# A change to a kernel

A Trainium2 kernel in raw Bass. Each change is traced through the code before it is run; then its result is given, and at the end why.

## The inputs

From the reference program:

~~~python
D_MODEL = 1024
BATCH = 1
SEQ = 1024
DEPTH = 1
DEC_BATCH = 8
DEC_SEQ = 1
PAST_LEN = 1024
PAGE_SIZE = 128
GLA_HEADS = 4
GLA_DK = D_MODEL // 16
GLA_DV = D_MODEL // 8
GLA_RANK = 16
GLA_TAU = 16.0
GLA_CHUNK = 16
DIFF_HEADS = 4
DIFF_HEAD_DIM = D_MODEL // 16
DIFF_V_DIM = 2 * DIFF_HEAD_DIM
Q_BLOCK = 128
GLA_QK = GLA_HEADS * GLA_DK
GLA_V = GLA_HEADS * GLA_DV
DIFF_QK = DIFF_HEADS * 2 * DIFF_HEAD_DIM
DIFF_V = DIFF_HEADS * DIFF_V_DIM
D_IN = 2 * GLA_QK + 2 * GLA_V + GLA_RANK + 2 * DIFF_QK + DIFF_V
D_MIX = GLA_V + DIFF_V
N_GROUPS = 4
EXPERTS_PER_GROUP = 4
N_EXPERTS = N_GROUPS * EXPERTS_PER_GROUP
EXPERT_FF = D_MODEL // 4
TOP_K_IN_GROUP = 2
EPS = 1e-6
kernel_name = 'hymba_gla_diffattn_hier_moe_step'
_drawn_inputs = setup_inputs
def setup_inputs(seed: int = 0) -> dict:
    key = jax.random.key(seed)
    ks = jax.random.split(key, 32)
    n_pages = PAST_LEN // PAGE_SIZE
    n_used = DEC_BATCH * n_pages
    n_pool = n_used + max(1, n_used // 4)
    def nrm(k, shape, scale):
        return jax.random.normal(k, shape, jnp.float32) * scale
    return {
        'x_prompt': nrm(ks[0], (BATCH, SEQ, D_MODEL), 1.0),
        'x_sample': nrm(ks[1], (DEC_BATCH, DEC_SEQ, D_MODEL), 1.0),
        'cache_k': nrm(ks[2], (DEPTH, n_pool, PAGE_SIZE, DIFF_HEADS, 2 * DIFF_HEAD_DIM), 1.0),
        'cache_v': nrm(ks[3], (DEPTH, n_pool, PAGE_SIZE, DIFF_HEADS, DIFF_V_DIM), 1.0),
        'state_gla': nrm(ks[4], (DEPTH, DEC_BATCH, GLA_HEADS, GLA_DK, GLA_DV), 1.0),
        'page_table': jax.random.permutation(ks[5], n_pool)[:n_used].reshape(DEC_BATCH, n_pages).astype(jnp.int32),
        'norm1_g': 1.0 + nrm(ks[6], (DEPTH, D_MODEL), 0.05),
        'w_in': nrm(ks[7], (DEPTH, D_MODEL, D_IN), D_MODEL ** -0.5),
        'w_a2': nrm(ks[8], (DEPTH, GLA_RANK, GLA_QK), GLA_RANK ** -0.5),
        'b_a': nrm(ks[9], (DEPTH, GLA_QK), 0.1),
        'gla_norm_g': 1.0 + nrm(ks[10], (DEPTH, GLA_DV), 0.05),
        'lambda_q1': nrm(ks[11], (DEPTH, DIFF_HEAD_DIM), 0.1),
        'lambda_k1': nrm(ks[12], (DEPTH, DIFF_HEAD_DIM), 0.1),
        'lambda_q2': nrm(ks[13], (DEPTH, DIFF_HEAD_DIM), 0.1),
        'lambda_k2': nrm(ks[14], (DEPTH, DIFF_HEAD_DIM), 0.1),
        'diff_norm_g': 1.0 + nrm(ks[15], (DEPTH, DIFF_V_DIM), 0.05),
        'w_out': nrm(ks[16], (DEPTH, D_MIX, D_MODEL), D_MIX ** -0.5),
        'norm2_g': 1.0 + nrm(ks[17], (DEPTH, D_MODEL), 0.05),
        'w_router_g': nrm(ks[18], (DEPTH, D_MODEL, N_GROUPS), D_MODEL ** -0.5),
        'b_router_g': nrm(ks[19], (DEPTH, N_GROUPS), 0.01),
        'w_router_e': nrm(ks[20], (DEPTH, N_GROUPS, D_MODEL, EXPERTS_PER_GROUP), D_MODEL ** -0.5),
        'b_router_e': nrm(ks[21], (DEPTH, N_GROUPS, EXPERTS_PER_GROUP), 0.01),
        'w_gate': nrm(ks[22], (DEPTH, N_EXPERTS, D_MODEL, EXPERT_FF), D_MODEL ** -0.5),
        'w_up': nrm(ks[23], (DEPTH, N_EXPERTS, D_MODEL, EXPERT_FF), D_MODEL ** -0.5),
        'w_down': nrm(ks[24], (DEPTH, N_EXPERTS, EXPERT_FF, D_MODEL), EXPERT_FF ** -0.5),
        'norm_f_g': 1.0 + nrm(ks[25], (D_MODEL,), 0.05),
    }
def setup_inputs(seed=0):
    import zlib
    import numpy as np
    out = dict(_drawn_inputs(seed))
    spreads = {}
    factors = {'b_router_g': 4.384, 'b_router_e': 5.61}
    for name, (base, spread) in spreads.items():
        noise = np.random.default_rng([zlib.crc32(name.encode()), seed]).standard_normal(out[name].shape)
        drawn = base * np.exp(spread * noise) if base else spread * noise
        out[name] = __import__('jax').numpy.asarray(drawn.astype(out[name].dtype))
    for name, factor in factors.items():
        out[name] = (out[name] * factor).astype(out[name].dtype)
    return out
~~~

## The kernel

This version passes the check below. Parts that the changes do not touch are left out, as marked.

~~~python
import math
from contextlib import ExitStack
import concourse.bass as bass
from concourse import mybir
F32 = mybir.dt.float32
F16 = mybir.dt.float16
I32 = mybir.dt.int32
ALU = mybir.AluOpType
ACT = mybir.ActivationFunctionType
AX = mybir.AxisListType.X
P = 128
D = 1024
KC = D // P
SEQ = 1024
NB = 8
T = SEQ + NB
NT = SEQ // P
H = 4
DK, DV = 64, 128
# ... lines 20 to 23 left out
CH = 344
# ... lines 25 to 30 left out
SC = 64.0
ISC2 = 1.0 / (SC * SC)
EPS = 1e-6
# ... lines 34 to 37 left out
DQ, GQK, CODE, GV, GR, DKG, DVG = range(7)
GROUPS = [("T", 1552, 512), ("T", 0, 512), ("T", 1536, RANK), ("N", 512, 512), ("N", 1024, 512),
          ("T", 2064, 512), ("N", 2576, 512)]
HALVES = []
for g, (_, c0, w) in enumerate(GROUPS):
# ... lines 43 to 51 left out
    for g, (kind, _, w) in enumerate(GROUPS):
# ... lines 53 to 59 left out
UNITS = proj_units()
UNIT_AT = {u: i for i, u in enumerate(UNITS)}
UNITS_TO = [sum(1 for u in UNITS if u[0] <= g) for g in range(len(GROUPS))]
DEC = {n: i + 1 for i, n in enumerate(("max", "exp_in", "sums", "masked", "new_in", "out1", "out2", "weights",
                                       "normed"))}
DEC_AT = 4
# ... lines 66 to 79 left out
    bank, nth, had = [], [], [0] * PB
    for u, (g, t, _) in enumerate(UNITS):
# ... lines 82 to 86 left out
BANK, NTH = unit_banks()
def build(nc, I, O):
    ctx = ExitStack()
    with ctx:
# ... lines 91 to 94 left out
        ps = ctx.enter_context(nc.psum_tensor("ps", [P, 8, 512], F32))
        hT_reg = sb("hT_reg", [P, 8 * T])
        mix_reg = sb("mix_reg", [P, 8 * T])
        w_reg = sb("w_reg", [P, 2 * 2048 + 2 * 4096])
# ... lines 99 to 104 left out
        stage = [w_reg[:, 2048 * s:2048 * (s + 1)] for s in range(2)]
# ... lines 106 to 144 left out
        junk = sb("junk", [P, D])
        ss = sb("ss", [P, 40])
        rst = sb("rst", [P, 40])
# ... lines 148 to 162 left out
        rinv = sb("rinv", [P, 3, H, 2])
# ... lines 164 to 187 left out
        zer16 = sb("zer16", [P, P], F16)
        identb = sb("identb", [P, P], F16)
        maskb = sb("maskb", [P, P], F16)
        xr = hT_reg[:, 0:2048].rearrange("p (s d) -> p s d", s=2)
        h2 = hT_reg[:, 2048:4096].rearrange("p (s d) -> p s d", s=2)
# ... lines 193 to 200 stand in the diff
        br = sb("br", [P, NG + NE])
        lg = sb("lg", [P, 9, NG + NE])
        gates = sb("gates", [P, 2, 9])
# ... lines 204 to 211 left out
        mst = [w_reg[:, 6144 * i:6144 * (i + 1)] for i in range(2)]
        gate = [kv[:, t // 4, 512 * (t % 4):512 * (t % 4) + 512] if t < NT else junk[:, 512:1024]
                for t in range(NT + 1)]
        f16 = lambda ap: ap.bitcast(F16)
# ... lines 216 to 219 left out
        egh, egl, euh, eul = [[f16(gu[i][j]).rearrange("p (k f) -> p k f", k=KC) for i in range(2)]
                              for j in range(4)]
        edh, edl = [[f16(gu[i][j]).rearrange("p (k f) -> p k f", k=2) for i in range(2)] for j in (4, 5)]
        xg = hT_reg[:, 0:4096].bitcast(F16).rearrange("p (s g c) -> p s g c", s=2, g=2)
        xT = hT_reg[:, 4096:4096 + 2 * KC * CAP].bitcast(F16).rearrange("p (s l k t) -> p s l k t", s=2, l=2, k=KC)
        yb = kv
        eg = junk[:, 0:2 * CAP]
        hid = junk[:, 2 * CAP:4 * CAP]
        hidh = gt[:, 0, 0:2 * CAP].bitcast(F16).rearrange("p (s f t) -> p s f t", s=2, f=2)
        hidl = gt[:, 1, 0:2 * CAP].bitcast(F16).rearrange("p (s f t) -> p s f t", s=2, f=2)
# ... lines 230 to 233 left out
        yg = [(w_reg[:, 2048 * t:2048 * (t + 1)] if t < 6 else mix_reg[:, 2048 * (t - 6):2048 * (t - 5)]).rearrange(
# ... lines 235 to 246 left out
        s_ms = sem("mean_squares")
        s_rs = sem("rstds")
# ... lines 249 to 254 left out
        s_wl = sem("w_lo")
        s_mm = sem("proj_unit")
# ... lines 257 to 300 left out
        s_wTe = sem("probs_transposed_read")
        s_pv = sem("attn_out")
        s_dsq = sem("attn_squares")
# ... lines 304 to 306 left out
        s_wo = [sem(f"w_out_stage{i}") for i in range(2)]
        s_woh = sem("w_out_hi")
        s_wol = sem("w_out_lo")
# ... lines 310 to 364 left out
        qd = nc.dram_tensor("q_scratch", [NB, 512], F32, kind="Internal").ap()
        h2d = nc.dram_tensor("h2_scratch", [T, 2 * D], F16, kind="Internal").ap()
        yd = nc.dram_tensor("y_scratch", [NE * CAP, D], F32, kind="Internal").ap()
        od = nc.dram_tensor("overflow_scratch", [NOV * P, D], F32, kind="Internal").ap()
        ck = I["cache_k"][0].rearrange("n p h e -> n p (h e)")
        cv = I["cache_v"][0].rearrange("n p h e -> n p (h e)")
        n_pool = I["cache_k"].shape[1]
        w_o = I["w_out"][0].rearrange("(k p) n -> p k n", p=P)
        UN = NT * H
# ... lines 374 to 380 stand in the diff
        def score_bank(u, m):
            return 2 * (u % 2) + m if u < 16 else 2 * m
        def scores(u, m):
# ... lines 384 to 386 left out
        REQ = [("d", i) for i in range(NT)] + [("x", t) for t in range(DEC_AT + 1)] + [("dec", 0)] \
            + [("x", t) for t in range(DEC_AT + 1, NT + 1)] \
            + [("f", t) for t in range(NT + 1)]
        def rcol(kind, t):
            if kind == "d":
                return slice(0, P), slice(4 * t, 4 * t + 4)
            if kind == "dec":
                return slice(0, NB), slice(36, 40)
            c = {"x": 0, "f": 16}[kind] + t
            return slice(0, rows(t)), slice(c, c + 1)
# ... lines 397 to 405 left out
        r_m, r_s, r_pt, r_mi, r_m1, r_m2, dd, r_tokv, r_valid = [work(9) for _ in range(9)]
        eg4, r_cand, ohg, r_le, oh1, oh2 = [work(9, 4) for _ in range(6)]
# ... lines 408 to 411 left out
        r_ne, r_oc, r_inc, r_ost = [work(16) for _ in range(4)]
# ... lines 413 to 433 left out
        def w_slot(sl, n):
            g, _, wd, off = HALVES[n]
# ... lines 436 to 449 left out
        def mix_hi(act, n, t, half):
            r = rows(t)
            act.wait_ge(s_mT, n + 1)
            act.activation(mixh[:, 4 * half:4 * half + 4, span(t)],
                           ps[:, 4 + n % 2, 0:4 * r].rearrange("p (k t) -> p k t", k=4),
                           ACT.Copy).then_inc(s_mh, 1)
        def mix_lo(dve, n, t, half):
# ... lines 457 to 459 left out
            dve.tensor_tensor(mixl[:, ks, span(t)],
                              ps[:, 4 + n % 2, 0:4 * r].rearrange("p (k t) -> p k t", k=4),
                              mixh[:, ks, span(t)], ALU.subtract).then_inc(s_ml, 1)
        def attn_hi_on(act, i):
            act.wait_ge(s_mT, MIXED + i + 1)
            act.activation(mixh[:, 4:8, span(i)], ps[:, 6 + i % 2, :].rearrange("p (k t) -> p k t", k=4),
                           ACT.Copy).then_inc(s_mh, 1)
        def attn_lo_on(dve, i):
            dve.wait_ge(s_mh, MIXED + i + 1)
            dve.tensor_tensor(mixl[:, 4:8, span(i)], ps[:, 6 + i % 2, :].rearrange("p (k t) -> p k t", k=4),
                              mixh[:, 4:8, span(i)], ALU.subtract).then_inc(s_ml, 1)
# ... lines 471 to 487 left out
        def _(sp):
            def load_x(t):
                sp.dma_start(xt(t), x_p[t] if t < NT else x_s).then_inc(s_x[X_SEM[t][0]], 16)
            def load_half(n):
                if n >= 2:
                    sp.wait_ge(s_wl, n - 1)
                _, c0, wd, _ = HALVES[n]
# ... lines 495 to 547 left out
            for n in range(HALVES_TO[DKG], HALVES_TO[DVG]):
                load_half(n)
            sp.wait_ge(s_sn, NB)
# ... lines 551 to 558 stand in the diff
                    sp.wait_ge(s_ks, 2)
                else:
                    sp.wait_ge(s_mx, NT + 1)
                for j in range(4):
                    i = NPG * (4 * (k // NPG) + j) + k % NPG
# ... lines 564 to 583 stand in the diff
            for t in range(-2, NT + 1):
                if t + 2 <= NT:
                    if t >= 0:
# ... lines 587 to 622 left out
            def overflow():
                sp.wait_ge(s_ovv, 1)
                for j in range(NOV):
                    sp.dma_start(od[P * j:P * j + P], junk[:]).then_inc(s_ovy, 16)
# ... lines 627 to 646 left out
        def _(pool):
# ... lines 648 to 670 left out
            for t in range(NT + 1):
                r = rows(t)
                pool.wait_ge(s_ms, t + 1)
                pool.tensor_tensor(rst[0:r, t:t + 1], rst[0:r, t:t + 1], neghalf[0:r, 0:1],
                                   ALU.pow).then_inc(s_rs, 1)
# ... lines 676 to 689 left out
            for t in range(NT + 1):
# ... lines 691 to 696 left out
                pool.tensor_tensor(g4, g4, glag[0:r].unsqueeze(1).to_broadcast([r, H, DV]), ALU.mult).then_inc(s_gs, 1)
# ... lines 698 to 700 left out
            pool.wait_ge(s_ms, NT + 2)
            pool.tensor_tensor(rst[:, 0:32], rst[:, 0:32], neghalf[:, 0:32], ALU.pow).then_inc(s_rs, 1)
            pool.wait_ge(s_ms, NT + 3)
            pool.tensor_tensor(rst[0:NB, 32:36], rst[0:NB, 32:36], neghalf[0:NB, 32:36],
                               ALU.pow).then_inc(s_rs, 1)
            def power(kind, t):
                pool.wait_ge(s_ms, NT + 3 + REQ.index((kind, t)) + 1)
                pr, cr = rcol(kind, t)
                pool.tensor_tensor(rst[pr, cr], rst[pr, cr], neghalf[pr, cr], ALU.pow).then_inc(s_rs, 1)
# ... lines 710 to 724 left out
            def split_first(done, s, part):
                dst, src, hi = expert_parts(s, 1)[part]
                pool.tensor_tensor(dst, src, hi, ALU.subtract).then_inc(done, 1)
# ... lines 728 to 779 left out
        def _(act):
# ... lines 781 to 787 left out
            def x_square(t):
# ... lines 789 to 792 left out
                act.activation(junk[0:r, :], xt(t)[0:r], ACT.Square, accum_out=ss[0:r, t:t + 1]).then_inc(s_ss, 1)
            def split_w(n):
                g = HALVES[n][0]
                if g >= 2:
                    act.wait_ge(s_mm, UNITS_TO[g - 2])
                act.wait_ge(s_w[n % 2], 16 * (n // 2 + 1))
                act.activation(w_slot(slot_h, n), w_stage(n), ACT.Copy, scale=SC).then_inc(s_wh, 1)
# ... lines 800 to 802 left out
            def h_hi(t):
                r = rows(t)
                for b in range(2):
                    bank = 4 + 2 * (t % 2) + b
                    act.wait_ge(s_xT, t + 1)
                    act.activation(hTh[:, 4 * b:4 * b + 4, span(t)],
                                   ps[:, bank, 0:4 * r].rearrange("p (k t) -> p k t", k=4),
                                   ACT.Copy).then_inc(s_hh, 1)
            def read_proj(g, blk, j, out, in_, scale, **kw):
                u = UNIT_AT[(g, blk, j)]
                act.wait_ge(s_mm, u + 1)
                return act.activation(out, in_, ACT.Copy, scale=scale, **kw), u
            def read_hi(u):
                g, blk, j = UNITS[u]
                act.wait_ge(s_mm, u + 1)
                act.activation((qdh if g == DQ else kdh)[:, blk, CH * j:CH * (j + 1)], ps[:, BANK[u], 0:CH], ACT.Copy,
                               scale=SC * ISC2).then_inc(s_hi, 1)
            def plain_read(u):
                g, blk, j = UNITS[u]
                act.wait_ge(s_mm, u + 1)
                act.activation(*plain_target(g, blk, j), ACT.Copy,
                               scale=plain_scale(g, blk)).then_inc(s_ev[BANK[u]], 1)
            def plain_reads(g, first=0):
                for u, (gg, _, _) in enumerate(UNITS):
                    if gg == g and u >= first and u % 2 == 0:
                        plain_read(u)
# ... lines 829 to 850 left out
            act.activation(qn, ps[0:NB, 4, :], ACT.Copy, scale=1.0 / SC).then_inc(s_knr, 1)
# ... lines 852 to 861 left out
            act.activation(dsc, dsc, ACT.Exp, scale=DK ** -0.5).then_inc(s_deca, 1)
            squares = [NT + 1]
            def out_square(r, t, h):
                act.wait_ge(s_ss, squares[0])
                act.activation(junk[0:r, 0:DV], gv[0:r, t, DV * h:DV * h + DV], ACT.Square,
                               accum_out=ss[0:r, H * t + h:H * t + h + 1]).then_inc(s_ss, 1)
# ... lines 868 to 872 left out
            def gate_read(t):
                r = rows(t)
                u = UNIT_AT[(GR, t, 0)]
                act.wait_ge(s_mm, u + 1)
# ... lines 877 to 882 left out
                act.activation(gate[t][0:r], ps[0:r, BANK[u], :], ACT.Copy, scale=ISC2).then_inc(s_ev[BANK[u]], 1)
                act.wait_ge(s_ev[BANK[u]], NTH[u])
                link(act.activation(gt[0:r, t % 2], gt[0:r, t % 2], ACT.Ln, bias=1.0))
                act.activation(gt[0:r, t % 2], gt[0:r, t % 2], ACT.Exp, scale=-1.0).then_inc(s_ge, 1)
            for p in range(2):
# ... lines 888 to 894 left out
                for i, buf in enumerate((ea, ek, eb, ed)):
                    act.wait_ge(s_arg, 4 * p + i + 1)
                    act.activation(buf, buf, ACT.Exp, scale=1.0 / TAU).then_inc(s_exp, 1)
                    if i == 1:
                        gate_read(4 * p + 1)
                act.activation(es, bc, ACT.Exp, scale=1.0 / TAU).then_inc(s_exp, 1)
                gate_read(4 * p + 2)
                gate_read(4 * p + 3)
                for c in range(NT + 1):
                    if c < NT:
# ... lines 905 to 908 left out
                        act.activation(kdn[:, n % 2], ps[:, 2, 0:P], ACT.Copy).then_inc(s_kdn, 1)
                    if c >= 1:
                        n = p * NT + c - 1
                        act.wait_ge(s_o, n + 1)
                        act.activation(gv[:, c - 1, 256 * p:256 * p + 256], ps[:, 6 + n % 2, 0:256],
                                       ACT.Copy).then_inc(s_oev, 1)
                    if c >= 2:
                        out_squares(p, c - 2)
                if p == 1:
                    split_group(DKG)
# ... lines 919 to 921 left out
            for i in range(12):
                read_hi(UNIT_AT[(DKG, 0, 0)] + i)
                if i == 2:
                    act.wait_ge(s_ks, 2)
                    act.activation(gv[0:NB, NT, :], ps[0:NB, 4, :], ACT.Copy).then_inc(s_osr, 1)
                    act.wait_ge(s_osr, 1)
                    for h in range(H):
                        out_square(NB, NT, h)
                if 3 <= i:
# ... lines 931 to 939 stand in the diff
                act.wait_ge(s_kn, t + 2)
                if t >= 4:
                    act.wait_ge(s_kout[t % 4], 16 * (t // 4))
                act.activation(knat[0:r, t % 4], ps[0:r, 4 + (t + 1) % 2, :], ACT.Copy,
                               scale=1.0 / SC).then_inc(s_knr, 1)
                act.wait_ge(s_knr, t + 2)
                dst = O["k_prompt"][0, 0, t * P:(t + 1) * P].rearrange("p h e -> p (h e)") if t < NT \
                    else O["k_sample"][0, :, 0].rearrange("b h e -> b (h e)")
# ... lines 948 to 957 stand in the diff
                    n = (i + 1) * P
                    for m in range(2):
                        act.wait_ge(s_nm, 2 * u + m + 1)
                        if u >= 3 and m == 0:
                            act.wait_ge(s_wT, FILL0[u - 2])
                        act.activation(prob[:, u % 3, m, 0:n], scores(u, m), ACT.Exp, scale=DK ** -0.5 * ISC2,
                                       bias=mxn[:, u % 2, m:m + 1],
                                       accum_out=rsum[:, i % 3, h, m:m + 1]).then_inc(s_p, 1)
                if 2 <= u < UN + 2:
                    v = u - 2
                    i = v // H
                    for f in range(fills(v)):
                        w = min(4, i + 1 - 4 * f)
                        act.wait_ge(s_wT, FILL0[v] + f + 1)
                        if v >= 2 and f == 0:
                            act.wait_ge(s_pv, v - 1)
# ... lines 974 to 980 stand in the diff
                if u == 8:
                    act.wait_ge(s_vq, VQ)
# ... lines 983 to 995 stand in the diff
                    attn_hi_on(act, (u - 10) // H)
            for t in range(NT + 2):
                if t <= NT:
                    r = rows(t)
# ... lines 1000 to 1004 left out
                    else:
                        act.wait_ge(s_dsq, UN)
                    act.activation(junk[0:r], x1[0:r, t], ACT.Square, accum_out=ss[0:r, t:t + 1]).then_inc(s_x1q, 1)
# ... lines 1008 to 1011 left out
                    act.activation(h2s[0:r, t % 2, 0:D], h2[0:r, t % 2], ACT.Copy).then_inc(s_h2h, 1)
                if t == DEC_AT:
                    act.wait_ge(s_dcm, 1)
                    act.wait_ge(s_x1q, t + 1)
                    for h in range(H):
                        if h:
                            act.wait_ge(s_deca, 2 + h)
                        act.activation(junk[0:NB, 0:DV], dod[:, DV * h:DV * h + DV], ACT.Square,
                                       accum_out=ss[0:NB, 36 + h:37 + h]).then_inc(s_deca, 1)
                if t == DEC_AT + 2:
                    act.wait_ge(s_mT, MIXED + NT + 1)
                    act.activation(mixh[:, 4:8, SEQ:T], ps[:, 7, 0:4 * NB].rearrange("p (k b) -> p k b", k=4),
                                   ACT.Copy).then_inc(s_mh, 1)
                if t >= 1:
# ... lines 1026 to 1030 left out
                    act.activation(h2T[:, v % 2, 0, :, 0:r], bank16(4)[:, 0:8 * r].rearrange("p (k t) -> p k t", k=KC),
                                   ACT.Copy)
                    act.activation(h2T[:, v % 2, 1, :, 0:r], bank16(5)[:, 0:8 * r].rearrange("p (k t) -> p k t", k=KC),
                                   ACT.Copy).then_inc(s_hTh, 1)
# ... lines 1035 to 1039 left out
            def split_gate_up(s, loaded):
                act.wait_ge(s_mw[s], loaded)
                for dst, src, _ in expert_parts(s, 0)[0:2]:
                    act.activation(dst, src, ACT.Copy, scale=SC).then_inc(s_mh2, 1)
            def split_down(s, loaded):
                act.wait_ge(s_mwd[s], loaded)
                dst, src, _ = expert_parts(s, 0)[2]
                act.activation(dst, src, ACT.Copy, scale=SC).then_inc(s_mhd, 1)
            def read_tokens(s, f, n):
                act.wait_ge(s_eT, n)
                act.activation(xT[:, s, f // 2, 4 * (f % 2):4 * (f % 2) + 4],
                               bank16(0)[:, 0:4 * CAP].rearrange("p (k t) -> p k t", k=4), ACT.Copy).then_inc(s_ea, 1)
            def slot(i, off, e=None):
# ... lines 1053 to 1055 left out
                if e != NE:
                    act.wait_ge(s_gup, at(1, 1))
                    act.activation(eg, ps[:, 2, 0:2 * CAP], ACT.Exp, scale=-ISC2).then_inc(s_sg, 1)
# ... lines 1059 to 1062 left out
                    act.activation(hidh[:, s], hid.rearrange("p (f t) -> p f t", f=2), ACT.Copy).then_inc(s_hh2, 1)
                if e != 0:
# ... lines 1065 to 1069 left out
                    act.activation(yb[0:CAP1, 1 - s, D:D + 512], ps[0:CAP1, 6, :], ACT.Copy, scale=ISC2).then_inc(s_ya, 1)
# ... lines 1071 to 1076 left out
            for s, part, loaded, n, done in ((0, 0, s_mw, 32, s_mh2), (0, 1, s_mw, 32, s_mh2), (0, 2, s_mwd, 16, s_mhd),
                                             (1, 0, s_mw, 32, s_mh2), (1, 1, s_mw, 32, s_mh2)):
                act.wait_ge(loaded[s], n)
                dst, src, _ = expert_parts(s, 0)[part]
                act.activation(dst, src, ACT.Copy, scale=SC)
                act.activation(src, src, ACT.Copy, scale=SC).then_inc(done, 1)
# ... lines 1083 to 1085 left out
            def overflow():
                with act.Fori(0, NOV) as j:
# ... lines 1088 to 1096 left out
                    act.activation(ovxT[:, 0], bank16(0).rearrange("p (k t) -> p k t", k=KC), ACT.Copy).then_inc(s_ova, 1)
                    act.wait_ge(s_ovp, p("gate_up"))
                    act.activation(ove, ps[:, 2, 0:2 * P], ACT.Exp, scale=-ISC2).then_inc(s_ova, 1)
                    act.wait_ge(s_ovv, v("hidden"))
                    act.activation(ovhh, ovhid.rearrange("p (f t) -> p f t", f=2), ACT.Copy).then_inc(s_ova, 1)
                    act.wait_ge(s_ovp, p("down"))
                    act.activation(yb[:, 0, 0:512], ps[:, 4, :], ACT.Copy, scale=ISC2).then_inc(s_ova, 1)
            when_overflow(act, overflow)
            for t in range(NT + 1):
# ... lines 1106 to 1108 left out
                act.activation(gt2[0:rows(t)], x1[0:rows(t), t], ACT.Square,
                               accum_out=ss[0:rows(t), 16 + t:17 + t]).then_inc(s_fs, 1)
        @block.vector
        def _(dve):
# ... lines 1113 to 1128 left out
            def x_mean(t):
                r = rows(t)
                dve.wait_ge(s_ss, t + 1)
                dve.tensor_scalar(rst[0:r, t:t + 1], ss[0:r, t:t + 1], 1.0 / D, EPS, ALU.mult,
                                  ALU.add).then_inc(s_ms, 1)
            def x_norm(t):
                r = rows(t)
                dve.wait_ge(s_rs, t + 1)
                dve.scalar_tensor_tensor(xt(t)[0:r], xt(t)[0:r], rst[0:r, t:t + 1], gbc[0:r, :], ALU.mult,
                                         ALU.mult).then_inc(s_xn, 1)
            def split_w(n):
                dve.wait_ge(s_wh, n + 1)
                dve.scalar_tensor_tensor(w_slot(slot_l, n), w_stage(n), SC, w_slot(slot_h, n), ALU.mult,
                                         ALU.subtract).then_inc(s_wl, 1)
# ... lines 1143 to 1153 left out
            def read_lo(u):
                g, blk, j = UNITS[u]
                hi, lo, n = (qdh, qdl, u) if g == DQ else (kdh, kdl, u - UNIT_AT[(DKG, 0, 0)] + 12)
                cs = slice(CH * j, CH * (j + 1))
# ... lines 1158 to 1160 left out
            def plain_read(u):
                g, blk, j = UNITS[u]
                dve.wait_ge(s_mm, u + 1)
                dve.tensor_scalar(*plain_target(g, blk, j), plain_scale(g, blk), None,
                                  ALU.mult).then_inc(s_ev[BANK[u]], 1)
# ... lines 1166 to 1188 left out
            def plain_reads(g, after=()):
                after = list(after)
                for u, (gg, blk, j) in enumerate(UNITS):
                    if gg != g or u % 2 == 0:
                        continue
                    plain_read(u)
                    for n in after.pop(0) if after else ():
                        page_scores(n)
# ... lines 1197 to 1222 left out
            dve.tensor_tensor(dsc, dsc, dmb[:].rearrange("p (b m) -> p b m", m=8).unsqueeze(2).to_broadcast(
                [P, NB, NPG, 8]), ALU.subtract).then_inc(s_dec, 1)
# ... lines 1225 to 1229 left out
            for p in range(2):
                for j in range(3):
                    cs = slice(CH * j, CH * (j + 1))
# ... lines 1233 to 1246 left out
                dve.tensor_tensor(per_chunk(ea), b3, m0.to_broadcast([P, NT, P]), ALU.subtract).then_inc(s_arg, 1)
                dve.tensor_tensor(k3[:, :, 0:64], m0.to_broadcast([P, NT, 64]), b3[:, :, 0:64], ALU.subtract)
                dve.tensor_tensor(k3[:, :, 64:P], m1.to_broadcast([P, NT, 64]), b3[:, :, 64:P],
                                  ALU.subtract).then_inc(s_arg, 1)
                dve.tensor_tensor(per_chunk(eb), b3[:, :, 64:P], m1.to_broadcast([P, NT, 64]),
                                  ALU.subtract).then_inc(s_arg, 1)
                dve.tensor_tensor(per_chunk(ed), last.to_broadcast([P, NT, P]), b3, ALU.subtract).then_inc(s_arg, 1)
# ... lines 1254 to 1313 left out
            dve.tensor_scalar(rst[:, 0:32], ss[:, 0:32], 1.0 / DV, EPS, ALU.mult, ALU.add).then_inc(s_ms, 1)
# ... lines 1315 to 1329 left out
            def gated(t):
# ... lines 1331 to 1334 left out
                if t == 0:
                    dve.wait_ge(s_rs, NT + 2)
                if t == NT:
                    dve.wait_ge(s_rs, NT + 3)
                for h in range(H):
                    hs = slice(DV * h, DV * h + DV)
                    ins = dve.scalar_tensor_tensor(gt[0:r, t % 2, hs], gv[0:r, t, hs],
                                                   rst[0:r, H * t + h:H * t + h + 1], gate[t][0:r, hs], ALU.mult,
                                                   ALU.mult)
                ins.then_inc(s_mx, 1)
            for i in range(12):
                read_lo(UNIT_AT[(DKG, 0, 0)] + i)
# ... lines 1347 to 1352 left out
                if i == 5:
                    dve.wait_ge(s_ss, NT + 1 + H * (NT + 1))
                    dve.tensor_scalar(rst[0:NB, 32:36], ss[0:NB, 32:36], 1.0 / DV, EPS, ALU.mult,
# ... lines 1356 to 1375 stand in the diff
                    dve.wait_ge(s_qk, 2 * u + ms.stop)
                    if u < 16:
                        sc = ps[:, score_bank(u, 0):score_bank(u, 0) + 2, 0:(u // H + 1) * P]
                    else:
                        sc = scores(u, ms.start)
                    link(dve.tensor_reduce(mxs[:, u % 2, ms], sc, AX, ALU.max))
                    dve.tensor_scalar(mxn[:, u % 2, ms], mxs[:, u % 2, ms], -DK ** -0.5 * ISC2, None,
                                      ALU.mult).then_inc(s_nm, ms.stop - ms.start)
            for u in range(UN + 8):
                if u % H == 3 and 11 <= u:
# ... lines 1386 to 1391 stand in the diff
                    n = (i + 1) * P
                    dve.wait_ge(s_p, 2 * v + 2)
                    link(dve.reciprocal(rinv[:, i % 3, h], rsum[:, i % 3, h]))
                    link(dve.scalar_tensor_tensor(comb[:, 0:1], rinv[:, i % 3, h, 1:2], rsum[:, i % 3, h, 0:1], nlam,
# ... lines 1396 to 1403 stand in the diff
                        ins = dve.tensor_tensor(vmask[:, s].rearrange("p (h v) -> p h v", h=H),
                                                ps[:, 6 + s, :].rearrange("p (h v) -> p h v", h=H),
                                                lhead[:].unsqueeze(2).to_broadcast([P, H, DV]), ALU.mult)
                    ins.then_inc(s_dec, 1)
                if u == 1:
# ... lines 1409 to 1413 left out
                    dve.tensor_tensor(dex[:, 0], pmax, nmax, ALU.subtract)
                    dve.tensor_tensor(dex[:, 1], snew, nmax, ALU.subtract).then_inc(s_dec, 1)
# ... lines 1416 to 1418 left out
                if u == 5:
# ... lines 1420 to 1423 left out
                    link(dve.tensor_tensor(dex, dex, rden.unsqueeze(1).to_broadcast([NB, 2, 8]), ALU.mult))
                    d4 = dex.rearrange("p i (h m) -> p i h m", m=2)
                    dve.tensor_copy(dcw[:, 0], d4[:, 0, :, 0])
# ... lines 1427 to 1436 stand in the diff
                        dve.wait_ge(s_mT, MIXED + i - 1)
                    for h in range(H):
                        hs = slice(DV * h, DV * h + DV)
# ... lines 1440 to 1443 left out
            link(dve.tensor_scalar(wrh[:], wr[:], SC, None, ALU.mult))
            dve.scalar_tensor_tensor(wrl[:], wr[:], SC, wrh[:], ALU.mult, ALU.subtract).then_inc(s_wrs, 1)
            dve.wait_ge(s_g1, 32)
            link(dve.tensor_scalar(gbc[:], gbc[:], SC, None, ALU.mult))
            for t in range(NT + 3):
                if t <= NT:
                    r = rows(t)
                    dve.wait_ge(s_xr[t % 2], 16 * (t // 2 + 1))
                    for half in range(2):
                        cs = slice(512 * half, 512 * half + 512)
                        dve.wait_ge(s_om, 2 * t + half + 1)
                        dve.scalar_tensor_tensor(x1[0:r, t, cs], ps[0:r, 2 * (t % 2) + half, :], ISC2, xr[0:r, t % 2, cs],
                                                 ALU.mult, ALU.add).then_inc(s_x1, 1)
                    dve.wait_ge(s_x1q, t + 1)
                    normed("x", t, D)
                    dve.scalar_tensor_tensor(h2[0:r, t % 2], x1[0:r, t], rst[0:r, t:t + 1], gbc[0:r], ALU.mult,
# ... lines 1460 to 1464 left out
                    dve.tensor_tensor(h2s[0:r, t % 2, D:2 * D], h2[0:r, t % 2], h2s[0:r, t % 2, 0:D],
                                      ALU.subtract).then_inc(s_h2l, 1)
                if t == DEC_AT:
                    dve.wait_ge(s_deca, 2 + H)
                    normed("dec", 0, DV)
# ... lines 1470 to 1474 left out
                if t == DEC_AT + 2:
                    dve.wait_ge(s_mh, MIXED + NT + 1)
                    dve.tensor_tensor(mixl[:, 4:8, SEQ:T], ps[:, 7, 0:4 * NB].rearrange("p (k b) -> p k b", k=4),
                                      mixh[:, 4:8, SEQ:T], ALU.subtract).then_inc(s_ml, 1)
# ... lines 1479 to 1493 left out
            dve.tensor_tensor(eg4, lgg, r_m.unsqueeze(2).to_broadcast([P, 9, 4]), ALU.subtract).then_inc(s_re, 1)
# ... lines 1495 to 1503 left out
            dve.tensor_tensor(dd, r_m2, r_m1, ALU.subtract).then_inc(s_re, 1)
# ... lines 1505 to 1576 left out
            def split_gate_up(s, n):
                for j, (dst, src, hi) in enumerate(expert_parts(s, 1)[0:2]):
                    dve.wait_ge(s_mh2, n + (j + 1))
                    dve.scalar_tensor_tensor(dst, src, SC, hi, ALU.mult, ALU.subtract).then_inc(s_mlo, 1)
            def split_down(s, n):
                dve.wait_ge(s_mhd, n + 1)
                dst, src, hi = expert_parts(s, 1)[2]
                dve.scalar_tensor_tensor(dst, src, SC, hi, ALU.mult, ALU.subtract).then_inc(s_mld, 1)
# ... lines 1585 to 1687 left out
        def _(pe):
# ... lines 1689 to 1702 left out
            def project(g, after=None, only=None):
                kind, _, wd = GROUPS[g]
# ... lines 1705 to 1707 left out
                for (gg, blk, j) in UNITS:
# ... lines 1709 to 1716 left out
                    for k in range(KC):
                        if kind == "T":
                            m = min(P, wd)
                            cs = slice(CH * j, CH * (j + 1))
# ... lines 1721 to 1851 left out
            def between_keys(blk, j):
# ... lines 1853 to 1860 left out
                if i in (6, 9, 11):
                    value_quad((6, 9, 11).index(i))
            project(DKG, after=between_keys)
            for u in range(UNIT_AT[(DKG, 3, 2)] - 3, UNIT_AT[(DKG, 3, 2)] + 1):
# ... lines 1865 to 1867 left out
            def between_values(t, _):
# ... lines 1869 to 1871 left out
            project(DVG, after=between_values)
# ... lines 1873 to 1877 left out
            def product(t):
                r = rows(t)
                pe.wait_ge(s_wol, KC // 2)
                pe.wait_ge(s_ml, MIXED + t + 1)
                pe.wait_ge(s_p, 2 * UN)
                if t >= 2:
                    pe.wait_ge(s_x1, 2 * (t - 1))
                for half in range(2):
# ... lines 1886 to 1892 stand in the diff
            pe.wait_ge(s_knr, NT + 2)
            for u in range(UN + 7):
                if u < UN:
# ... lines 1896 to 1909 left out
                    for c in range(0, n if u < 16 else 0, 512):
                        ks = slice(c, min(n, c + 512))
                        own = ks.stop == n
                        for part, (lh, rh) in enumerate(((qdh, kdh), (qdh, kdl), (qdl, kdh))):
# ... lines 1914 to 1920 left out
                if 2 <= u < UN + 2:
# ... lines 1922 to 1933 left out
                if 3 <= u < UN + 3:
# ... lines 1935 to 1944 left out
                    ins.then_inc(s_pv, 1)
# ... lines 1946 to 1958 left out
            for t in range(NT + 3):
                if t == DEC_AT + 2:
                    pe.wait_ge(s_dec, DEC["normed"])
# ... lines 1962 to 1966 left out
                if 1 <= t <= NT + 1:
# ... lines 1968 to 1973 left out
                    else:
                        pe.wait_ge(s_wTe, FILL0[UN])
# ... lines 1976 to 2002 left out
            def transpose_tokens(s, loaded, e4, e2):
                pe.wait_ge(s_gx[s], loaded)
                for f in range(4):
                    lo, kh = f // 2, f % 2
                    if e2 is not None or f >= 2:
                        pe.wait_ge((s_ea, s_ev2)[kh], (0 if e2 is None else e2) + lo)
# ... lines 2009 to 2014 left out
            def slot(i, off, e=None):
# ... lines 2016 to 2033 left out
                if e != 0:
# ... lines 2035 to 2040 left out
                    for g, (r0, r1) in enumerate(((0, P), (P, CAP))):
                        for half in range(2):
                            cs = slice(512 * half, 512 * half + 512)
# ... lines 2044 to 2050 left out
            def overflow():
                with pe.Fori(0, NOV) as j:
# ... lines 2053 to 2073 left out
                    for half in range(2):
                        cs = slice(512 * half, 512 * half + 512)
# ... lines 2076 to 2098 left out
~~~

## The check

Each version is built for the chip and then run in the instruction-level simulator with its race detector on. The run must end, and the outputs must be finite and agree with the reference within bounds. A version can fail by a data race, a semaphore race, a deadlock, NaN or inf, wrong values, a read of memory that it has not written, or a refusal by the build. The simulator fills memory that was never written with NaN and refuses most reads of bytes that still belong to an earlier tile.

## Change 1, to the kernel above

~~~diff
--- before.py
+++ after.py
@@ -193,8 +193,8 @@
         h2s = hT_reg[:, 4096:6144].bitcast(F16).rearrange("p (s d) -> p s d", s=2)
         h2T = hT_reg[:, 6144:8192].bitcast(F16).rearrange("p (s l k t) -> p s l k t", s=2, l=2, k=KC)
         x1 = dg_reg[:, 0:9 * D].rearrange("p (t d) -> p t d", t=9)
-        woh = w_reg[:, 4096:8192].bitcast(F16).rearrange("p (k n) -> p k n", k=KC)
-        wol = w_reg[:, 8192:12288].bitcast(F16).rearrange("p (k n) -> p k n", k=KC)
+        wo_hl = [[w_reg[:, o + 2048 * lo:o + 2048 * (lo + 1)].bitcast(F16).rearrange("p (k n) -> p k n", k=KC // 2)
+                  for lo in range(2)] for o in (8192, 4096)]
         wr = sb("wr", [P, KC, NG + NE])
         wrh = sb("wrh", [P, KC, NG + NE], F16)
         wrl = sb("wrl", [P, KC, NG + NE], F16)
@@ -374,7 +374,9 @@
         VBUF = [0 if k < VQ_ONE else (k - VQ_ONE + 1) % 3 for k in range(VQ)]
         VNTH = [VBUF[:k + 1].count(VBUF[k]) for k in range(VQ)]
         VBEFORE = [max([i for i in range(k) if VBUF[i] == VBUF[k]], default=-1) for k in range(VQ)]
-        WO_AT = (3, 6, 9, 12)
+        WO_AT = (2, 6)
+        def wo_part(c, lo):
+            return wo_hl[c // 2][lo][:, 2 * (c % 2):2 * (c % 2) + 2]
         def fills(u):
             return (u // H + 1 + 3) // 4
         FILL0 = [sum(fills(v) for v in range(u)) for u in range(UN + 1)]
@@ -551,8 +553,18 @@
             for a in range(2):
                 sp.dma_start(O["gla_sample"][0].rearrange("b (a h) k v -> a (h k) b v", a=2)[a],
                              st[:, a]).then_inc(s_out, 16)
+            def load_wo(c):
+                if c >= 2:
+                    sp.wait_ge(s_wol, c - 1)
+                else:
+                    sp.wait_ge(s_wl, len(HALVES))
+                sp.dma_start(stage[c % 2].rearrange("p (k n) -> p k n", k=2),
+                             w_o[:, 2 * c:2 * c + 2]).then_inc(s_wo[c % 2], 16)
             sp.wait_ge(s_out, 32)
             for k in range(VQ):
+                if k == 2:
+                    load_wo(0)
+                    load_wo(1)
                 if VBEFORE[k] >= 0:
                     sp.wait_ge(s_vq, VBEFORE[k] + 1)
                 elif VBUF[k] == 0:
@@ -564,20 +576,13 @@
                     page = sp.value_load(ptab[0:1, i:i + 1], min_val=0, max_val=n_pool - 1)
                     sp.dma_start(vq[VBUF[k]][:, j], cv[bass.ds(page, 1)].rearrange("n p c -> p (n c)")
                                  ).then_inc(s_vp[VBUF[k]], 16)
-            def load_wo(c):
-                if c >= 2:
-                    sp.wait_ge(s_wol, c - 1)
-                else:
-                    sp.wait_ge(s_wl, len(HALVES))
-                sp.dma_start(stage[c % 2].rearrange("p (k n) -> p k n", k=2),
-                             w_o[:, 2 * c:2 * c + 2]).then_inc(s_wo[c % 2], 16)
             for t in range(NT + 1):
                 u = UNIT_AT[(DVG, t, 0)]
                 sp.wait_ge(s_ev[BANK[u]], NTH[u])
                 dst = O["v_prompt"][0, 0, t * P:(t + 1) * P].rearrange("p h e -> p (h e)") if t < NT \
                     else O["v_sample"][0, :, 0].rearrange("b h e -> b (h e)")
                 sp.dma_start(dst, vd[0:rows(t), t]).then_inc(s_out, 16)
-            for c in range(KC // 2):
+            for c in range(2, KC // 2):
                 load_wo(c)
             sp.wait_ge(s_wTe, FILL0[UN])
             sp.wait_ge(s_pv, UN)
@@ -931,9 +936,17 @@
                     mix_hi(act, i - 3, i - 3, 0)
                 if i == 7:
                     split_group(DVG)
+            def split_wo(c):
+                if c == 0:
+                    act.wait_ge(s_mm, UNITS_TO[DKG])
+                act.wait_ge(s_wo[c % 2], 16 * (c // 2 + 1))
+                act.activation(wo_part(c, 0), stage[c % 2].rearrange("p (k n) -> p k n", k=2), ACT.Copy,
+                               scale=SC).then_inc(s_woh, 1)
             for t in range(NT + 1):
                 r = rows(t)
                 u = UNIT_AT[(DVG, t, 0)]
+                if t in (3, 5):
+                    split_wo(t // 2 - 1)
                 if u % 2 == 0:
                     act.wait_ge(s_mm, u + 1)
                     act.activation(*plain_target(DVG, t, 0), ACT.Copy, scale=ISC2).then_inc(s_ev[BANK[u]], 1)
@@ -948,10 +961,6 @@
                 act.dma_start(dst, knat[0:r, t % 4]).then_inc(s_kout[t % 4], 16)
             for i in range(4):
                 act.wait_ge(s_kout[i], 16 * (NT // 4 + (i == 0)))
-            def split_wo(c):
-                act.wait_ge(s_wo[c % 2], 16 * (c // 2 + 1))
-                act.activation(woh[:, 2 * c:2 * c + 2], stage[c % 2].rearrange("p (k n) -> p k n", k=2), ACT.Copy,
-                               scale=SC).then_inc(s_woh, 1)
             for u in range(UN + 7):
                 if u < UN:
                     i, h = u // H, u % H
@@ -974,7 +983,7 @@
                         act.activation(wT[:, v % 2, 4 * f:4 * f + w], ps[:, 4 + (FILL0[v] + f) % 2, 0:P * w].rearrange(
                             "p (j q) -> p j q", j=w), ACT.Copy).then_inc(s_wTe, 1)
                 if u in WO_AT:
-                    split_wo(WO_AT.index(u))
+                    split_wo(2 + WO_AT.index(u))
                 if u == 3:
                     act.wait_ge(s_dec, DEC["new_in"])
                     act.activation(dex, dex, ACT.Exp, scale=DK ** -0.5).then_inc(s_deca, 1)
@@ -983,13 +992,13 @@
                     act.wait_ge(s_dec, DEC["new_in"])
                     act.wait_ge(s_qd, 16)
                     act.dma_start(gbc[:], I["norm2_g"][0].partition_broadcast(P)).then_inc(s_g1, 16)
-                if u % H == 3 and 7 <= u < UN + 7:
+                if u % H in (3, 0) and 7 <= u < UN + 6:
                     i = (u - 7) // H
                     act.wait_ge(s_pv, H * (i + 1))
-                    for h in range(H):
-                        if i or h:
-                            act.wait_ge(s_dsq, H * i + h)
-                        act.activation(junk[:, 0:DV], ps[:, 6 + i % 2, DV * h:DV * h + DV], ACT.Square,
+                    for h in (0, 1) if u % H == 3 else (2, 3):
+                        if i:
+                            act.wait_ge(s_dsq, H * (i - 1) + h + 1)
+                        act.activation(junk[:, DV * h:DV * h + DV], ps[:, 6 + i % 2, DV * h:DV * h + DV], ACT.Square,
                                        scale=rinv[:, i % 3, h, 0:1], accum_out=ss[:, 4 * i + h:4 * i + h + 1]
                                        ).then_inc(s_dsq, 1)
                 if u % H == 2 and 10 <= u:
@@ -1356,20 +1365,27 @@
                                       ALU.add).then_inc(s_ms, 1)
                 if i == 7:
                     split_group(DVG)
-            plain_reads(DVG)
+            def split_wo(c):
+                dve.wait_ge(s_woh, c + 1)
+                dve.scalar_tensor_tensor(wo_part(c, 1), stage[c % 2].rearrange("p (k n) -> p k n", k=2), SC,
+                                         wo_part(c, 0), ALU.mult, ALU.subtract).then_inc(s_wol, 1)
+            odd = [u for u, (g, _, _) in enumerate(UNITS) if g == DVG and u % 2]
+            for n, u in enumerate(odd):
+                plain_read(u)
+                if n in (1, 2):
+                    split_wo(n - 1)
             dve.wait_ge(s_lexp, 1)
             link(dve.scalar_tensor_tensor(nlam, lamw[:, 3:4], -LAM_INIT, lamw[:, 2:3], ALU.add, ALU.subtract))
             dve.wait_ge(s_par, 16 * N_PAR)
             link(dve.tensor_scalar(dgain[:], dgain[:], SC * (1.0 - LAM_INIT), None, ALU.mult))
-            def split_wo(c):
-                dve.wait_ge(s_woh, c + 1)
-                dve.scalar_tensor_tensor(wol[:, 2 * c:2 * c + 2], stage[c % 2].rearrange("p (k n) -> p k n", k=2), SC,
-                                         woh[:, 2 * c:2 * c + 2], ALU.mult, ALU.subtract).then_inc(s_wol, 1)
+            def mean(kind, t, n):
+                pr, cr = rcol(kind, t)
+                dve.tensor_scalar(rst[pr, cr], ss[pr, cr], 1.0 / n, EPS, ALU.mult, ALU.add).then_inc(s_ms, 1)
+            def rooted(kind, t):
+                dve.wait_ge(s_rs, NT + 3 + REQ.index((kind, t)) + 1)
             def normed(kind, t, n):
-                pr, cr = rcol(kind, t)
-                k = REQ.index((kind, t))
-                dve.tensor_scalar(rst[pr, cr], ss[pr, cr], 1.0 / n, EPS, ALU.mult, ALU.add).then_inc(s_ms, 1)
-                dve.wait_ge(s_rs, NT + 3 + k + 1)
+                mean(kind, t, n)
+                rooted(kind, t)
             def maxima(u):
                 maps = (slice(0, 2),) if u < 16 else (slice(0, 1), slice(1, 2))
                 for ms in maps:
@@ -1386,6 +1402,9 @@
                     attn_lo_on(dve, (u - 11) // H)
                 if u < UN:
                     maxima(u)
+                if u % H == 1 and u >= 9:
+                    dve.wait_ge(s_dsq, H * ((u - 9) // H + 1))
+                    mean("d", (u - 9) // H, DV)
                 if 1 <= u <= UN:
                     v = u - 1
                     i, h = v // H, v % H
@@ -1396,8 +1415,8 @@
                                                   ALU.mult, ALU.mult))
                     dve.scalar_tensor_tensor(prob[:, v % 3, 0, 0:n], prob[:, v % 3, 1, 0:n], comb[:, 0:1],
                                              prob[:, v % 3, 0, 0:n], ALU.mult, ALU.add).then_inc(s_wc, 1)
-                if u in WO_AT:
-                    split_wo(WO_AT.index(u))
+                if u - 1 in WO_AT:
+                    split_wo(2 + WO_AT.index(u - 1))
                 if u == 0:
                     dve.wait_ge(s_vq, VQ)
                     for s in range(2):
@@ -1427,10 +1446,9 @@
                     dve.tensor_scalar(dcw[:, 1], d4[:, 0, :, 1], nlam[0:NB], None, ALU.mult)
                     dve.scalar_tensor_tensor(dcw[:, 2], d4[:, 1, :, 1], nlam[0:NB], d4[:, 1, :, 0], ALU.mult,
                                              ALU.add).then_inc(s_dec, 1)
-                if u % H == 0 and u >= 8:
-                    i = (u - 8) // H
-                    dve.wait_ge(s_dsq, H * (i + 1))
-                    normed("d", i, DV)
+                if u % H == 1 and u >= 9:
+                    i = (u - 9) // H
+                    rooted("d", i)
                     f = comb4[:, i % 2]
                     link(dve.tensor_tensor(f, rst[:, 4 * i:4 * i + 4], rinv[:, i % 3, :, 0], ALU.mult))
                     if i >= 2:
@@ -1886,7 +1904,8 @@
                     cs = slice(512 * half, 512 * half + 512)
                     for k in range(KC):
                         ins = split_mm(ps[0:r, 2 * (t % 2) + half, :], mixh[:, k, span(t)], mixl[:, k, span(t)],
-                                       woh[:, k, cs], wol[:, k, cs], k == 0, k == KC - 1)
+                                       wo_hl[k // 4][0][:, k % 4, cs], wo_hl[k // 4][1][:, k % 4, cs], k == 0,
+                                       k == KC - 1)
                     ins.then_inc(s_om, 1)
             for u in range(len(UNITS) - PB, len(UNITS)):
                 pe.wait_ge(s_ev[BANK[u]], NTH[u])
~~~

### Trace

1. Hunks in order.
- `woh`/`wol` become `wo_hl`, four F16 views of `w_reg`: chunks 0,1 at words 8192:12288, chunks 2,3 at 4096:8192.
- `WO_AT` becomes (2, 6), and `wo_part` is added.
- SP: `load_wo(0)` and `load_wo(1)` move before value load k=2; the tail loop starts at c=2.
- ACT: `split_wo(0)` and `split_wo(1)` run at t=3 and t=5 of the DVG loop, the other two at u=2 and u=6.
- ACT: the squares are halved over u%4==3 and u%4==0, with `junk` slices per head and new `s_dsq` waits.
- DVE: `plain_reads(DVG)` is opened up with `split_wo(0)`, `split_wo(1)`. `normed` is split into `mean` and `rooted`. The "d" work moves from u%4==0 to u%4==1. Late splits run at u=3 and u=7.
- PE: `product` reads `wo_hl`.

2. Shapes. A view is 2048 fp32 words, so 4096 F16, so [4, 1024]. Chunk c covers k=2c and 2c+1, stored in `wo_hl[c // 2]` at 2*(c%2). c=1 gives k=2,3 in part 0, rows 2,3; c=3 gives k=6,7 in part 1, rows 2,3. PE reads `wo_hl[k // 4][..][:, k % 4]`, and k=7 gives part 1, row 3. A stage of 2048 words is [2, 1024] fp32, which matches. Each operand is an SBUF slice with the dtypes of before. Each of the 32 views' k rows used is written before `s_wol` reaches 4, which `product` awaits.

3. Can the early stage loads overwrite projection weights? `sp.wait_ge(s_wl, len(HALVES))` needs every DVE low split, and each follows its ACT high split through `s_wh`. Both stages are then free. c=2 waits for `s_wol` 1, c=3 for `s_wol` 2, and the DVE split follows the ACT read through `s_woh`. ACT waits for `s_wo` 16, 16, 32, 32, matching two loads per stage.

4. Does that SP wait close a cycle with the value loads? It stands before k=2. The last DVE split is at key read i=7. PE calls `value_quad` at i=6, 9, 11 with indices 0, 1, 2. Quads 0 and 1 are issued by SP before the wait; k=1 waits at most for `s_vq` 1, produced by PE at i=6. DVE i=7 needs the PE units up to 7, not quad 2. ACT's `split_group(DVG)` needs loads that `load_half` issued earlier on SP. So `s_wl` fills, then k=2 is issued, before PE's need at i=11. The body of `value_quad` is left out; the index list is what is visible.

5. Are words 8192:12288 free at ACT t=3? ACT waits for `s_mm` at `UNITS_TO[DKG]`. DKG is group 5 and DVG group 6, and ACT's reuse rule `UNITS_TO[g - 2]` shows two alternating slots. If slot 1 is 8192:12288 with both its halves, all its readers are finished. The slot definitions are left out. `w_reg` has the form `2 * 2048 + 2 * 4096`, which fits one 4096-word block per slot, but does not prove it. A layout of all highs then all lows would put DVG's live low weights at 8192.

6. DVG loop counts. Units before DVG are 12+12+3+9+9+12 = 57, so t=0 is unit 57, odd. DVE reads t=0,2,4,6,8 and ACT reads 1,3,5,7. DVE reads t=2, then waits for `s_woh` 1. ACT produces it before reading t=3, having needed key transposes through t=2. DVE then reads t=4 and waits for `s_woh` 2, which ACT gives before reading t=5. ACT's t=4 work needs `s_kn` 6, PE progress around unit 4 or 5. The bank of unit 4 can be waiting on unit 0 or 1, both read by then. DVE needs nothing from ACT that ACT gets only after that DVE step. No cycle appears, though `PB` and `between_values` are partly left out.

7. Late splits. ACT at u=2 has passed `s_nm` 6, so PE had completed scores issued after DVG's matmuls; words 4096:8192 are free. DVE at u=3 waits for `s_woh` 3, given by ACT at u=2; at u=7 for `s_woh` 4, given at u=6. SP's c=2 and c=3 loads depend on DVG reads and earlier `s_wol` values, both before this loop, and on value loads that DVE u=0 already awaits.

8. Squares. i=0: u=7 does h=0,1 and u=8 does h=2,3, as (8-7)//4 = 0. i=1: u=11 and 12. i=7: u=35 and 36, both under 38; u=39 is outside. Total is 32, what `s_dsq, UN` expects. For i=1, h=0 the wait is `s_dsq` 1, which is the previous write of that `junk` slice; for i=7, h=3 it is 28, again that slice. At i=0 the four slices are disjoint. Older `junk` writes: `x_square` covers all columns, and `out_square` waited for its `s_ss`. Columns 0:512 do not meet `gate[8]` at 512:1024. Other `junk` users in left-out lines cannot be judged.

9. DVE at u=9 waits for `s_dsq` 4, from ACT u=8. ACT u=8 needs `s_nm` 18 (DVE u=8), PE transposes of v=6 (after DVE u=7's `s_wc`) and `s_pv` 5 (PE u=7). None needs DVE past u=8. Middle trip: u=17, i=2, waits for 12, given at ACT u=16. Last: u=37, i=7, waits for 32, given at u=36. `mean` raises `s_ms`, Pool answers in `REQ` order, and `rooted` waits for that index before `rst` is read. No other `s_ms` increment lies between.

10. Does PE need the normalised rows earlier than u=9? PE's transposes are left out. Were PE to wait at u=8, DVE `maxima(9)` would starve. ACT consumes them at u=10 (`u % H == 2 and 10 <= u`), and PE's loop runs to u=38 while its printed attention work ends at u=34. That points to transposes at u=10 and on to 38, one trip after DVE.

11. PSUM and `rinv`. The Trainium skill says two engines in one bank and quadrant collide, reads included. ACT reads bank 6+i%2 until u=4i+8; DVE reads it only after all four squares. `attn_lo_on` for i-1 uses the other bank. Slot `i % 3` of `rinv` is rewritten from DVE u=4i+13, after its `s_dsq` wait and its own read at u=4i+9.

12. Weighing: no printed line yields a fault. The riskiest access is ACT's write of `wo_part(0, 0)` while DVG matmuls run, closed by `act.wait_ge(s_mm, UNITS_TO[DKG])` given the alternating slots. What remains is the unseen slot layout and PE's transpose position, where a race or a deadlock could sit. The forecast is a pass.

Verdict before the run: it passes the check (chance of passing: 82 in 100).

### Result

The version passed the check. It also gave the right result on a Trainium2 chip.

## Why change 1 passed

A near version failed with a data race:

~~~text
PsumBankConflict: PSUM bank conflict (core 0): Activation READ(ps) and the earlier PE WRITE(ps) both use PSUM bank 6, partitions 0-31, and nothing orders them: the earlier instruction is PE instruction #2055 and engine Activation is only synchronized with PE instructions through #2054.
Prior Instruction I-8501 :  PE Matmult wait:S[probs_transposed_read]>=2 out=[dt.float32@ps_set+3200:[[4096, 128], [1, 128]]] in=[dt.float32@dg_reg_set+8384:[[12864, 128], [1, 128]], dt.float32@hT_reg_set+7168:[[8256, 128], [1, 128]]] start_tensor_calc=True stop_tensor_calc=True tile_size=(128, 128) tile_position=(0, 0)  update:S[attn_out]++1
[cut]
~~~

From that version to this one:

~~~diff
--- before.py
+++ after.py
@@ -993,13 +993,13 @@
                     act.wait_ge(s_qd, 16)
                     act.dma_start(gbc[:], I["norm2_g"][0].partition_broadcast(P)).then_inc(s_g1, 16)
-                if 4 <= u < UN + 4:
-                    v = u - 4
-                    i, h = v // H, v % H
-                    act.wait_ge(s_pv, v + 1)
-                    if v >= H:
-                        act.wait_ge(s_dsq, v - H + 1)
-                    act.activation(junk[:, DV * h:DV * h + DV], ps[:, 6 + i % 2, DV * h:DV * h + DV], ACT.Square,
-                                   scale=rinv[:, i % 3, h, 0:1], accum_out=ss[:, 4 * i + h:4 * i + h + 1]
-                                   ).then_inc(s_dsq, 1)
+                if u % H in (3, 0) and 7 <= u < UN + 6:
+                    i = (u - 7) // H
+                    act.wait_ge(s_pv, H * (i + 1))
+                    for h in (0, 1) if u % H == 3 else (2, 3):
+                        if i:
+                            act.wait_ge(s_dsq, H * (i - 1) + h + 1)
+                        act.activation(junk[:, DV * h:DV * h + DV], ps[:, 6 + i % 2, DV * h:DV * h + DV], ACT.Square,
+                                       scale=rinv[:, i % 3, h, 0:1], accum_out=ss[:, 4 * i + h:4 * i + h + 1]
+                                       ).then_inc(s_dsq, 1)
                 if u % H == 2 and 10 <= u:
                     attn_hi_on(act, (u - 10) // H)
@@ -1401,9 +1401,9 @@
                 if u % H == 3 and 11 <= u:
                     attn_lo_on(dve, (u - 11) // H)
-                if u % H == 0 and u >= 8:
-                    dve.wait_ge(s_dsq, H * ((u - 8) // H + 1))
-                    mean("d", (u - 8) // H, DV)
                 if u < UN:
                     maxima(u)
+                if u % H == 1 and u >= 9:
+                    dve.wait_ge(s_dsq, H * ((u - 9) // H + 1))
+                    mean("d", (u - 9) // H, DV)
                 if 1 <= u <= UN:
                     v = u - 1
@@ -1447,6 +1447,6 @@
                     dve.scalar_tensor_tensor(dcw[:, 2], d4[:, 1, :, 1], nlam[0:NB], d4[:, 1, :, 0], ALU.mult,
                                              ALU.add).then_inc(s_dec, 1)
-                if u % H == 0 and u >= 8:
-                    i = (u - 8) // H
+                if u % H == 1 and u >= 9:
+                    i = (u - 9) // H
                     rooted("d", i)
                     f = comb4[:, i % 2]
~~~

The weak place is ACT's square of attention output in `ps[:, 6 + i % 2, ...]`. All four heads of a tile share one PSUM bank, and PE writes them one after another. In this version both halves of the squares, at `u % H == 3` and `u % H == 0`, first execute `act.wait_ge(s_pv, H * (i + 1))`. PE has then written all four heads of tile i, and tile i+1 goes to the other bank. That wait also stands in the passing kernel; the change keeps it while spreading the squares over two trips.

The near version squared each head as it came, after `act.wait_ge(s_pv, v + 1)`. That orders ACT behind the heads up to v only, not behind the later heads of the same tile. Its message shows ACT reading bank 6 against PE instruction #2055, with ACT synchronized only through #2054. The prior write is at `ps_set+3200`, which is 6 × 512 + 128: bank 6, head 1. ACT's read is likely head 0 of tile 0. The columns are disjoint, but the PSUM page forbids two engines in one bank and quadrant at once, whatever the columns. That rule is the page's, and the checker's message applies it.

PE's return to the bank for tile i+2 is guarded in left-out lines.

The trace in hindsight. The forecast was right, but no step closed the deciding pair. Step 11 raised bank collisions and then treated only ACT against DVE; it never cited `s_pv, H * (i + 1)` against PE's later heads. Step 9 mentioned `s_pv` only for deadlock.

False steps:
- Step 11: "ACT reads bank 6+i%2 until u=4i+8". `attn_hi_on` reads that bank again at u=4i+10.
- Step 2: "Each of the 32 views' k rows". There are four views of four rows, 16 in all.

Steps 5 and 10 rested on left-out lines, the slot layout and PE's transpose position; step 4 relied on the unseen body of `value_quad`, step 6 on `PB`. The pass settles those doubts for the checker, and the chip gave the right result.

To carry over. When per-head reads of a shared PSUM bank are moved earlier or spread out, check that every PE write still to come into that bank and quadrant is either covered by the reader's wait or itself ordered behind the reader, not only the writes to the columns it reads.
